# A change to a kernel

A Trainium2 kernel in Tile for eight cores. Each change is traced through the code before it is run; then its result is given, and at the end why.

## The inputs

From the reference program:

~~~python
D_MODEL = 1024
BATCH = 1
SEQ = 512
DEPTH = 2
N_A = DEPTH // 2
N_B = DEPTH - N_A
PLE_DIM = 256
SSM_WIDTH = D_MODEL
SSM_GROUP = 16
SSM_GROUPS = SSM_WIDTH // SSM_GROUP
SSM_STATE = 64
SSM_CHUNK = 128
DT_MIN = 0.001
DT_MAX = 0.1
HEAD_DIM = 64
V_DIM = 2 * HEAD_DIM
N_HEADS = D_MODEL // V_DIM
ATTN_WIDTH = N_HEADS * V_DIM
Q_BLOCK = 128
REL_BUCKETS = 32
REL_MAX_EXACT = REL_BUCKETS // 2
REL_MAX_DIST = 128
EPS = 1e-6
NEG_INF = -1e30
kernel_name = "yoco_s5_diffattn_hybrid"
_drawn_inputs = setup_float32
def setup_float32(seed: int = 0) -> dict:
    key = jax.random.key(0)
    ks = iter(jax.random.split(key, 40))
    def nrm(shape, std):
        return jax.random.normal(next(ks), shape, jnp.float32) * std
    def gain(shape):
        return 1.0 + nrm(shape, 0.02)
    E, G, P, C = SSM_WIDTH, SSM_GROUPS, SSM_STATE, SSM_GROUP
    inp = {}
    inp['x'] = nrm((BATCH, SEQ, D_MODEL), 1.0)
    inp['p'] = nrm((DEPTH, BATCH, SEQ, PLE_DIM), 1.0)
    inp['a_norm_g'] = gain((N_A, D_MODEL))
    inp['a_w_in'] = nrm((N_A, D_MODEL, 2 * E), D_MODEL ** -0.5)
    inp['a_lam_re'] = -0.5 + nrm((N_A, G, P), 0.01)
    inp['a_lam_im'] = jnp.float32(math.pi) * jnp.arange(P, dtype=jnp.float32) + nrm((N_A, G, P), 0.01)
    inp['a_log_dt'] = jax.random.uniform(next(ks), (N_A, G), jnp.float32, math.log(DT_MIN), math.log(DT_MAX))
    inp['a_b_re'] = nrm((N_A, G, P, C), (2 * C) ** -0.5)
    inp['a_b_im'] = nrm((N_A, G, P, C), (2 * C) ** -0.5)
    inp['a_c_re'] = nrm((N_A, G, C, P), 0.5)
    inp['a_c_im'] = nrm((N_A, G, C, P), 0.5)
    inp['a_d'] = nrm((N_A, E), 1.0)
    inp['a_w_glu'] = nrm((N_A, E, 2 * E), E ** -0.5)
    inp['a_w_out'] = nrm((N_A, E, D_MODEL), E ** -0.5)
    inp['kv_norm_g'] = gain((D_MODEL,))
    inp['w_k'] = nrm((D_MODEL, N_HEADS * 2 * HEAD_DIM), D_MODEL ** -0.5)
    inp['w_v'] = nrm((D_MODEL, N_HEADS * V_DIM), D_MODEL ** -0.5)
    inp['k_norm_g'] = gain((HEAD_DIM,))
    inp['b_norm_g'] = gain((N_B, D_MODEL))
    inp['b_w_in'] = nrm((N_B, D_MODEL, N_HEADS * 2 * HEAD_DIM + ATTN_WIDTH), D_MODEL ** -0.5)
    inp['b_q_norm_g'] = gain((N_B, HEAD_DIM))
    inp['b_lam_q1'] = nrm((N_B, HEAD_DIM), 0.1)
    inp['b_lam_k1'] = nrm((N_B, HEAD_DIM), 0.1)
    inp['b_lam_q2'] = nrm((N_B, HEAD_DIM), 0.1)
    inp['b_lam_k2'] = nrm((N_B, HEAD_DIM), 0.1)
    inp['b_subln_g'] = gain((N_B, V_DIM))
    inp['b_w_out'] = nrm((N_B, ATTN_WIDTH, D_MODEL), ATTN_WIDTH ** -0.5)
    inp['rel_bias'] = nrm((REL_BUCKETS, N_HEADS), 0.5)
    inp['ple_w_proj'] = nrm((DEPTH, PLE_DIM, D_MODEL), 0.5 * PLE_DIM ** -0.5)
    inp['ple_w_gate'] = nrm((DEPTH, D_MODEL, D_MODEL), D_MODEL ** -0.5)
    return inp
def setup_float32(seed=0):
    import zlib
    import numpy as np
    out = dict(_drawn_inputs(seed))
    spreads = {}
    factors = {'a_norm_g': 7.872,
     'a_lam_re': 8.0,
     'kv_norm_g': 5.733,
     'k_norm_g': 8.0,
     'b_norm_g': 5.893,
     'b_q_norm_g': 8.0,
     'b_lam_q1': 5.462,
     'b_lam_k1': 8.0,
     'b_subln_g': 8.0}
    for name, (base, spread) in spreads.items():
        noise = np.random.default_rng([zlib.crc32(name.encode()), seed]).standard_normal(out[name].shape)
        drawn = base * np.exp(spread * noise) if base else spread * noise
        out[name] = __import__('jax').numpy.asarray(drawn.astype(out[name].dtype))
    for name, factor in factors.items():
        out[name] = (out[name] * factor).astype(out[name].dtype)
    return out
def setup_inputs():
    return {k: jnp.asarray(v).astype(jnp.bfloat16) for k, v in setup_float32(0).items()}
~~~

## The kernel

This version passes the check below. Parts that the changes do not touch are left out, as marked.

~~~python
import math
import ml_dtypes
import numpy as np
import concourse.bass as bass
import concourse.tile as tile
from concourse import mybir
from concourse.replica_groups import PhysicalAddress, get_dma_mask_from_physical, logical_to_physical_core_id
F32 = mybir.dt.float32
F16 = mybir.dt.float16
BF = mybir.dt.bfloat16
A = mybir.AluOpType
AF = mybir.ActivationFunctionType
AX = mybir.AxisListType
GROUPS = [list(range(8))]
EPS = 1e-6
LAM_INIT = 0.8 - 0.6 * math.exp(-0.3)
TWO_PI = 6.283185
def input_shard_spec():
    s = ("core_a", "core_b", "hbm")
    return {
        "x": (None, s, None),
        "p": (None, None, s, None),
# ... lines 23 to 34 left out
def _bucket(rel):
    n = max(rel, 0)
    if n < 16:
        return n
    nf = np.float32(n)
    v = np.log(nf / np.float32(16)) / np.float32(math.log(128 / 16)) * np.float32(16)
    return min(16 + int(np.float32(v)), 31)
def _consts():
# ... lines 43 to 46 left out
    for x in range(640):
        rel = 511 - x
        if rel >= 0:
            oh[_bucket(rel), x] = 1
        else:
            oh[32, x] = 1
    sel = np.zeros((2, 8, 4, 128), np.float32)
# ... lines 54 to 57 left out
def kernel(tc, ins, outs):
    nc = tc.nc
    out = outs[0]
    V, S, G, PE, SP = nc.vector, nc.scalar, nc.gpsimd, nc.tensor, nc.sync
# ... lines 62 to 67 left out
    with ExitStack() as es:
        sb = es.enter_context(tc.sbuf_pool(name="sb", bufs=1))
# ... lines 70 to 72 left out
        dr = es.enter_context(tc.tile_pool(name="dr", bufs=1, space=bass.MemoryType.DRAM))
        es.enter_context(nc.allow_non_contiguous_dma(reason="small parameter layouts"))
        es.enter_context(nc.allow_low_precision(reason="fp16 activations"))
        def bank(name, shape=None, dt=F32):
            return ps.tile(shape or [128, 512], dt, name=name, tag="b")
        ET = mybir.EngineType
# ... lines 79 to 82 left out
        AG = dict(repeat="R p f -> S p R f")
        A2A = dict(rearrange="R p S f -> S p R f")
        def open_(dsts, stream):
            cm = tc.collective(replica_groups=GROUPS, shared_outs=dsts, sems=len(dsts), stream=stream)
            return cm, cm.__enter__(), dsts
        def push(opened, first, srcs, **kw):
            cm, cc, dsts = opened
            these = list(zip(dsts[first:], srcs, cc.sems[first:]))
            incs = [cc.remote_dma_broadcast_einops(d, s_, remote_sem=rs, **kw) for d, s_, rs in these]
            for (d, _, rs), inc in zip(these, incs):
                cc.wait_inc(rs, inc, acquire=[d])
        def send_(opened, srcs, between=None, **kw):
            cm, cc, dsts = opened
            incs = []
            for d, s_, rs in zip(dsts, srcs, cc.sems):
                if incs and between:
                    between()
                incs.append(cc.remote_dma_broadcast_einops(d, s_, remote_sem=rs, **kw))
            for d, rs, inc in zip(dsts, cc.sems, incs):
                cc.wait_inc(rs, inc, acquire=[d])
            cm.__exit__(None, None, None)
        xt0 = sb.tile([128, 2, 8, 4, 64], F16, name="xt0")
        yallt = sb.tile([128, 2, 8, 256], F16, name="yallt")
        yall = [yallt[:, h] for h in range(2)]
        y2a = sb.tile([128, 8, 64], F16, name="y2a")
        xallt = sb.tile([128, 4, 8, 2, 64], F16, name="xallt")
        xall = [xallt[:, i] for i in range(4)]
        stall = sb.tile([128, 8, 2, 64], F16, name="stall")
        o2a = sb.tile([128, 8, 64], F16, name="o2a")
        V1 = sb.tile([16, 128], BF, name="V1")
        ldt = sb.tile([4, 2], BF, name="ldt")
        cst = sb.tile([128, 73], F32, name="cst")
        bt = sb.tile([128, 2, 4, 16], BF, name="bt")
        ct_n = sb.tile([128, 2, 64], BF, name="ct_n")
        xo = sb.tile([64, 1024], BF, name="xo")
        idb = sb.tile([128, 128], BF, name="idb")
        SP.dma_start(out=xo[:], in_=ins["x"][0])
        S.dma_start(out=idb[:], in_=id_d[:, :])
        SP.dma_start(out=V1[0:4, :], in_=ins["a_lam_re"][0].rearrange("(q g) p -> q (g p)", g=2))
        SP.dma_start(out=V1[4:8, :], in_=ins["a_lam_im"][0].rearrange("(q g) p -> q (g p)", g=2))
        S.dma_start(out=V1[8:16, :], in_=ins["a_norm_g"][0].rearrange("(k p) -> k p", p=128))
        G.dma_start(out=ldt[:], in_=ins["a_log_dt"][0, :].rearrange("(q g) -> q g", g=2))
        G.dma_start(out=cst[:], in_=cst_d[:, :])
        c0 = open_([xt0[:, h].rearrange("p r k t -> p r (k t)") for h in range(2)], "c0")
        pid = SP.partition_id()
        wuz = sb.tile([128, 8, 2, 128], BF, name="wuz", tag="wa")
# ... lines 129 to 135 left out
        wproj = sb.tile([128, 2, 2, 1024], BF, name="wproj")
        V2 = sb.tile([20, 128], BF, name="V2")
        rb = sb.tile([33, 1], BF, name="rb")
        lv = sb.tile([1, 4, 64], BF, name="lv")
        V.memset(rb[:], -1e30)
        two = lambda ap: ap.unsqueeze(1).to_broadcast([1, 2, 64])
# ... lines 142 to 148 left out
        dum = sb.tile([128, 1], F32, name="dum")
        V.memset(dum[:], 1.0)
        dum2 = sb.tile([128, 1], F32, name="dum2")
        def preload(f):
            S.activation(dum2[:], dum[:], f)
        preload(AF.Exp)
        W = sb.tile([128, 2, 9, 2, 16, 4], F16, name="W")
        KB = sb.tile([128, 8, 128], F16, name="KB")
        XW = sb.tile([128, 2, 8, 4, 2, 16], F16, name="XW")
        id16 = sb.tile([128, 128], F16, name="id16")
        ones = sb.tile([128, 128], BF, name="ones")
        bones = sb.tile([128, 128], BF, name="bones")
        k64 = sb.tile([1, 128], BF, name="k64")
# ... lines 162 to 164 left out
        wm = sb.tile([128, 512], BF, name="wm")
        V.memset(wm[:], 0.0)
        V.memset(ones[:], 1.0)
        V.memset(k64[:], 64.0)
        mgc = sb.tile([128, 2], F32, name="mgc")
# ... lines 170 to 173 left out
        S4 = [psS.tile([128, 512], F32, name=f"S4{i}", tag=f"S4{i}") for i in range(4)]
        wbank = [S4[0][:]]
        def warm(n):
            for _ in range(n):
                PE.matmul(wbank[0], lhsT=ones[:], rhs=wm[:], start=True, stop=True)
        ncst = cst[:, 0:9]
        mcst = cst[:, 9:73]
        ssx = sb.tile([64, 1], F32, name="ssx")
        rsx = sb.tile([64, 1], F32, name="rsx")
        junk = rot.tile([128, 1024], BF, name="junk", tag="big")
        xn = sb.tile([64, 1024], F16, name="xn")
        ldw = sb.tile([4, 2, 64], BF, name="ldw")
        V.tensor_copy(ldw[:], ldt[:].unsqueeze(2).to_broadcast([4, 2, 64]))
        V.scalar_tensor_tensor(junk[0:64, :], xo[:], 1.0, xo[:], A.mult, A.mult, accum_out=ssx[:])
        vps = bank("vps", [128, 20], BF)
        warm(3)
        PE.transpose(vps[:, 0:16], V1[:], idb[0:16, 0:16])
        PE.transpose(vps[:, 16:20], ldw[:].rearrange("q g p -> q (g p)"), idb[0:4, 0:4])
        warm(6)
        pv = sb.tile([128, 20], F32, name="pv")
        V.tensor_copy(pv[:], vps[:])
        V.tensor_copy(id16[:], idb[:])
        lr, li, g_a, ld = pv[:, 0:4], pv[:, 4:8], pv[:, 8:16], pv[:, 16:20]
        dt_ = sb.tile([128, 4], F32, name="dt_")
        S.activation(dt_[:], ld, AF.Exp)
        aa = sb.tile([128, 4], F32, name="aa")
        th = sb.tile([128, 4], F32, name="th")
        na = sb.tile([128, 9, 4], F32, name="na")
        mg = sb.tile([128, 9, 4], F32, name="mg")
        MAGIC = 12582912.0
        angS = sb.tile([128, 2, 36], F32, name="angS")
        rndS = sb.tile([128, 2, 36], F32, name="rndS")
# ... lines 206 to 208 left out
        hvx = sb.tile([64, 1], F32, name="hvx")
        ntx = sb.tile([64, 1], F32, name="ntx")
# ... lines 211 to 220 left out
        V.scalar_tensor_tensor(rsx[:], ntx[:], 1.5, rsx[:], A.add, A.mult)
        V.tensor_tensor(angS[:], angS[:], rndS[:], A.subtract)
        V.scalar_tensor_tensor(ntx[:], rsx[:], rsx[:], hvx[:], A.mult, A.mult)
        S.activation(mg[:], na[:], AF.Exp)
        preload(AF.Sin)
        scS = sb.tile([128, 2, 36], F32, name="scS")
        S.activation(scS[:], angS[:], AF.Sin, scale=TWO_PI)
        t8 = sb.tile([128, 4], F32, name="t8")
        t8r = sb.tile([128, 4], F32, name="t8r")
        G.tensor_scalar(t8[:], th[:], 8.0, None, A.mult)
        G.tensor_scalar(t8r[:], t8[:], MAGIC, -MAGIC, A.add, A.add)
        G.tensor_tensor(t8[:], t8[:], t8r[:], A.subtract)
        ang = sb.tile([128, 2, 256], F32, name="ang")
        rnd = sb.tile([128, 2, 256], F32, name="rnd")
# ... lines 235 to 241 left out
        fm = sb.tile([128, 8, 4], F32, name="fm")
# ... lines 243 to 249 left out
        pw = sb.tile([128, 2, 36], F32, name="pw")
# ... lines 251 to 255 left out
        pws = sb.tile([128, 3, 9, 4], F16, name="pws")
        xh0 = [sb.tile([128, 4, 64], F16, name=f"xh0{h}") for h in range(2)]
        xtp = [bank(f"xtp{h}", [128, 4, 64], F16) for h in range(2)]
        for k in range(8):
            PE.transpose(xtp[k // 4][:, k % 4], xn[:, k * 128 : (k + 1) * 128], id16[0:64, 0:64])
        warm(3)
        V.tensor_tensor(
            xh0[0][:], xtp[0][:], g_a[:, 0:4].unsqueeze(2).to_broadcast([128, 4, 64]), A.mult
        )
        for k in range(4):
            S.mul(xh0[1][:, k], xtp[1][:, k], g_a[:, 4 + k : 5 + k])
        S.mul(pws[:, 0], Ar, 1.0 / 64)
        S.mul(pws[:, 1], Ai, -1.0 / 64)
        S.mul(pws[:, 2], Ar, -1.0 / 64)
        V.tensor_scalar(nr, Ar[:, 1], -1.0, None, A.add)
        V.tensor_tensor(f2, Ai[:, 1], li, A.mult)
# ... lines 272 to 274 left out
        V.tensor_tensor(f1, f1, f2, A.add)
        V.tensor_tensor(f3, f3, f4, A.subtract)
        V.scalar_tensor_tensor(fr, f1, 64.0, den, A.mult, A.mult)
        V.scalar_tensor_tensor(fi, f3, 64.0, den, A.mult, A.mult)
        R = sb.tile([128, 4, 2, 64], F32, name="R")
        def rot_setup():
            G.tensor_copy(
                R[:].rearrange("p q r k -> p q (r k)"),
                mg[:, 8].unsqueeze(2).to_broadcast([128, 4, 128]),
            )
            G.memset(R[:, :, :, 0:1], 0.0)
            G.tensor_tensor(ang[:, 0], ang[:, 0], rnd[:, 0], A.subtract)
        send_(c0, [xh0[h][:].rearrange("p k t -> p (k t)") for h in range(2)], between=rot_setup, **AG)
        c1 = open_(yall, "c1")
        wg = sb.tile([128, 8, 2, 128], BF, name="wg")
        pt = sb.tile([64, 2, 256], BF, name="pt")
        wout = sb.tile([128, 8, 1024], BF, name="wout", tag="wo")
        wgate = sb.tile([128, 8, 1024], BF, name="wgate", tag="wgt")
        wkv = sb.tile([128, 8, 2, 128], BF, name="wkv")
        wqz = sb.tile([128, 8, 2, 128], BF, name="wqz")
        oh = sb.tile([33, 640], BF, name="oh")
        sel = sb.tile([16, 512], BF, name="sel")
# ... lines 297 to 309 left out
        sc = sb.tile([128, 3, 4, 64], F16, name="sc")
        scf = sc[:].rearrange("p s q k -> p s (q k)")
        ctp = bank("ctp", [128, 2, 128], BF)
        for r in range(2):
            PE.transpose(ctp[0:64, r], ct_n[:, r], idb[:])
            PE.transpose(ctp[64:128, r], ct_n[:, r], idb[:])
        CP = sb.tile([128, 2, 16, 4], BF, name="CP")
        for g2 in range(2):
# ... lines 318 to 326 left out
        gg = sb.tile([128, 7, 8, 4], F32, name="gg")
# ... lines 328 to 331 left out
        V.tensor_tensor(gg[:, 6], Ai[:, 0:8], b8(fr), A.mult)
        V.tensor_tensor(gg[:, 0], gg[:, 3], gg[:, 4], A.subtract)
        V.tensor_tensor(gg[:, 1], gg[:, 5], gg[:, 6], A.add)
        V.tensor_scalar(gg[:, 2], gg[:, 1], -1.0, None, A.mult)
        TX = sb.tile([128, 4, 8, 4, 16], F16, name="TX")
        def cprod(eng, dst, coef, mat, n):
            eng.tensor_tensor(
                dst,
                coef.unsqueeze(3).to_broadcast([128, n, 4, 16]),
                mat.unsqueeze(1).to_broadcast([128, n, 4, 16]),
                A.mult,
            )
        def cadd(eng, dst, T, r):
            for g2 in range(2):
                pr = slice(64 * g2, 64 * g2 + 64)
                eng.tensor_tensor(
                    dst[pr, r, :, :, g2].rearrange("p n q c -> p (n q) c"),
                    T[pr, 2 * r].rearrange("p n q c -> p (n q) c"),
                    T[pr, 2 * r + 1].rearrange("p n q c -> p (n q) c"),
                    A.add,
                )
        XS = sb.tile([128, 2, 8, 128], F16, name="XS")
        def xs_transpose(xp, r, n0, n1):
            for n in range(n0, n1):
                PE.transpose(xp[:, n - n0], XW[:, r, n].rearrange("p q g c -> p (q g c)"), id16[:])
        def wprod(eng, dst, coef, mat):
            eng.tensor_tensor(
                dst,
                coef.unsqueeze(2).to_broadcast([128, 9, 16, 4]),
                mat.unsqueeze(1).to_broadcast([128, 9, 16, 4]),
                A.mult,
            )
        def wadd(eng, r):
            for g2 in range(2):
                pr = slice(64 * g2, 64 * g2 + 64)
                eng.tensor_tensor(
                    W[pr, r, :, g2].rearrange("p n c q -> p n (c q)"),
                    TW[pr, 2 * r].rearrange("p n c q -> p n (c q)"),
                    TW[pr, 2 * r + 1].rearrange("p n c q -> p n (c q)"),
                    A.add,
                )
        TW = sb.tile([128, 4, 9, 16, 4], F16, name="TW", tag="wb")
# ... lines 374 to 382 left out
        wprod(V, TW[:, 2], pws[:, 2], CP[:, 1])
        warm(4)
        pu = bank("pu")
        def pu_half(h):
            for k in range(4 * h, 4 * h + 4):
                PE.matmul(pu[:], lhsT=wuz[:, k, 0], rhs=xt0[:, k // 4, :, k % 4], start=k == 0, stop=k == 7)
        u = sb.tile([128, 8, 64], F16, name="u")
        pu_half(0)
        xp0 = bank("xp0", [128, 8, 128], F16)
        xs_transpose(xp0, 0, 0, 8)
        S.copy(XS[:, 0], xp0[:])
        pu_half(1)
        V.tensor_copy(u[:], pu[:].rearrange("p (k j) -> p j k", j=8))
        xp1 = [bank(f"xp1{h}", [128, 4, 128], F16) for h in range(2)]
        for h in range(2):
            xs_transpose(xp1[h], 1, 4 * h, 4 * h + 4)
# ... lines 399 to 402 left out
        for r in range(2):
            for j in range(8):
                for q in range(4):
                    rows = slice(32 * q, 32 * q + 32)
                    PE.matmul(
                        S4[q][:, r * 64 : r * 64 + 64],
                        lhsT=XS[rows, r, 7 - j],
                        rhs=u[rows, j],
# ... lines 411 to 413 left out
        Sv = sb.tile([128, 4, 2, 64], F16, name="Sv")
        for q in range(4):
            S.copy(Sv[:, q].rearrange("p r k -> p (r k)"), S4[q][:, 0:128])
        preload(AF.Gelu_apprx_tanh)
        P1 = sb.tile([128, 4, 2, 64], F16, name="P1")
        P2 = sb.tile([128, 4, 2, 64], F16, name="P2")
        gt = sb.tile([128, 4, 2, 64], F16, name="gt")
        H = sb.tile([128, 4, 2, 64], F16, name="H")
        Q1 = sb.tile([128, 4, 2, 64], F16, name="Q1")
        Q2 = sb.tile([128, 4, 2, 64], F16, name="Q2")
        def hv(t_, h):
            return t_[:, 2 * h : 2 * h + 2]
        def fl(t_, h):
            return hv(t_, h).rearrange("p q r k -> p (q r k)")
        def rotate(d1, d2, src, h):
            sch = sc[:, :, 2 * h : 2 * h + 2]
            V.tensor_tensor(hv(d2, h)[:, :, 0], hv(src, h)[:, :, 1], sch[:, 0], A.mult)
            V.tensor_tensor(hv(d2, h)[:, :, 1], hv(src, h)[:, :, 0], sch[:, 2], A.mult)
            V.tensor_tensor(
                hv(d1, h), hv(src, h), sch[:, 1].unsqueeze(2).to_broadcast([128, 2, 2, 64]), A.mult
            )
# ... lines 435 to 440 left out
        rotate(Q1, Q2, gt, 0)
        V.tensor_tensor(hv(H, 0), hv(Q1, 0), hv(Q2, 0), A.subtract)
        rotate(Q1, Q2, gt, 1)
        V.tensor_tensor(hv(H, 1), hv(Q1, 1), hv(Q2, 1), A.subtract)
        vp2 = bank("vp2", [128, 20], BF)
        PE.transpose(vp2[:], V2[:], idb[0:20, 0:20])
        pv2 = sb.tile([128, 20], F32, name="pv2")
        S.copy(pv2[:], vp2[:])
        g_kv, g_b = pv2[:, 0:8], pv2[:, 8:16]
        g_sub, g_q, g_k, dcol = (pv2[:, 16 + i : 17 + i] for i in range(4))
        pz = bank("pz")
        def pz_part(k0, k1):
            for k in range(k0, k1):
                PE.matmul(pz[:], lhsT=wuz[:, k, 1], rhs=xt0[:, k // 4, :, k % 4], start=k == 0, stop=k == 7)
        pz_part(0, 5)
        kp = bank("kp", [128, 8, 32])
        for q in range(4):
            for r in range(2):
# ... lines 459 to 469 left out
        did = sb.tile([128, 128], F16, name="did")
        G.tensor_scalar(did[:], id16[:], dcol, None, A.mult)
        G.tensor_tensor(KB[:, 0], KB[:, 0], did[:], A.add)
        tz = sb.tile([128, 512], F32, name="tz", tag="f2a")
        S.activation(tz[:], pz[:], AF.Tanh, scale=0.5)
        yp = bank("yp", [128, 8, 64])
        for tau in range(8):
            PE.matmul(
                yp[:, tau:8], lhsT=KB[:, tau], rhs=u[:, 0 : 8 - tau], start=tau == 0, stop=False,
                skip_group_check=True,
            )
        for q2 in range(2):
            for r in range(2):
                for j in range(8):
                    for q in (2 * q2, 2 * q2 + 1):
                        PE.matmul(
                            yp[32 * q : 32 * q + 32, j, 1:64],
                            lhsT=W[:, r, j + 1, :, :, q].rearrange("p g c -> p (g c)"),
                            rhs=H[:, q, r, 0:63],
                            start=False,
                            stop=(q2 == 1 and r == 1 and j == 7),
                            skip_group_check=True,
                        )
        y = [sb.tile([128, 256], F16, name=f"y{h}") for h in range(2)]
# ... lines 494 to 499 left out
        zz = sb.tile([128, 512], F32, name="zz", tag="f2b")
        V.scalar_tensor_tensor(zz[:], tz[:], 1.0, pz[:], A.add, A.mult)
        def transpose_own(dst, src, n, ident, dt, scale=1.0):
            tp = bank("tpo", [128, n, 64], dt)
            for k in range(n):
                PE.transpose(tp[:, k], src[:, k * 128 : (k + 1) * 128], ident[0:64, 0:64])
            S.mul(dst, tp[:], scale)
        xoT = sb.tile([128, 8, 64], BF, name="xoT")
        transpose_own(xoT[:], xo[:], 8, idb, BF)
        pTt = []
        for l in range(2):
            pT = sb.tile([128, 2, 64], BF, name=f"pT{l}")
            transpose_own(pT[:], pt[:, l], 2, idb, BF, scale=1.0 - 0.5 * l)
            pTt.append(pT)
        pp = sb.tile([128, 8, 64], F16, name="pp")
        ppt = [sb.tile([128, 512], F16, name=f"ppt{l}") for l in range(2)]
        def ple_proj(l):
            pps = bank("pps", [128, 8, 64])
            for c in range(8):
                for k in range(2):
                    PE.matmul(
                        pps[:, c],
                        lhsT=wproj[:, l, k, c * 128 : (c + 1) * 128],
                        rhs=pTt[l][:, k],
                        start=k == 0,
                        stop=k == 1,
                    )
            S.mul(pp[:], pps[:], 0.5)
        def ple_tok(l, o_):
            for k in range(2):
                for a in range(2):
                    PE.matmul(
                        o_[64 * a : 64 * a + 64, :], lhsT=pTt[l][:, k],
                        rhs=wproj[:, l, k, 512 * a : 512 * a + 512], start=k == 0, stop=k == 1,
                    )
            S.mul(ppt[l][:], o_, 0.5 + 0.5 * l)
        warm(3)
        line = sb.tile([128, 640], BF, name="line")
        for h in range(2):
            lp = bank("lp", [128, 320])
            PE.matmul(
                lp[:], lhsT=rb[:].to_broadcast([33, 128]), rhs=oh[:, 320 * h : 320 * h + 320],
                start=True, stop=True,
            )
            S.copy(line[:, 320 * h : 320 * h + 320], lp[:])
# ... lines 545 to 547 left out
        scr = dr.tile([128 * 640], BF, name="scr")
        TB = sb.tile([128, 512], BF, name="TB")
        skew = scr[127 : 127 + 128 * 639].rearrange("(p f) -> p f", f=639)[:, 0:512]
        lp2 = sb.tile([1, 2, 64], F32, name="lp2")
        V.tensor_tensor(lp2[:], lv[:, 0::2], lv[:, 1::2], A.mult)
        lse = sb.tile([1, 2], F32, name="lse")
        V.reduce_sum(lse[:], lp2[:], axis=AX.X)
        gsub = sb.tile([128, 1], F32, name="gsub")
        V.tensor_scalar(gsub[:], g_sub, 0.5 * (1.0 - LAM_INIT), None, A.mult)
        gq8 = sb.tile([128, 1], F32, name="gq8")
        V.tensor_scalar(gq8[:], g_q, 0.125, None, A.mult)
        y2 = sb.tile([128, 8, 64], F16, name="y2")
        y2f = y2[:].rearrange("p s f -> p (s f)")
        for h in range(2):
            pgb = bank("pgb", [128, 256])
            pga = bank("pga", [128, 256])
            for k in range(8):
                PE.matmul(pgb[:], lhsT=wg[:, k, 1], rhs=yall[h][:, k], start=k == 0, stop=k == 7)
            for k in range(8):
                PE.matmul(pga[:], lhsT=wg[:, k, 0], rhs=yall[h][:, k], start=k == 0, stop=k == 7)
            tb = rot.tile([128, 256], F32, name="tb")
# ... lines 569 to 572 left out
        ple_proj(0)
        ple_tok(0, bank("ppk")[:])
        warm(2)
        send_(c2, [y2[:]], **A2A)
        c3 = open_(
# ... lines 578 to 583 left out
        SP.dma_start(out=scr[:].rearrange("(p f) -> p f", f=640), in_=line[:])
        SP.dma_start(out=wkv[:, :, 0, :], in_=ins["w_k"].rearrange("(k p) n -> p k n", p=128))
        bwin = ins["b_w_in"][0].rearrange("(k p) n -> p k n", p=128)
        SP.dma_start(out=wqz[:, :, 0], in_=bwin[:, :, bass.ds(pid * 128, 128)])
        wkvf = sb.tile([128, 8, 2, 128], F16, name="wkvf")
        wqzf = sb.tile([128, 8, 2, 128], F16, name="wqzf", tag="wb")
        def square64(sq, xs, h):
            S.activation(sq[:, 4 * h : 4 * h + 4], xs, AF.Square)
        def sumsq64(sp_, sq, h):
            for c in range(4 * h, 4 * h + 4):
                PE.matmul(sp_[:], lhsT=ones[:], rhs=sq[:, c], start=c == 0, stop=c == 7)
        def meansq64(sp_, name):
            ms = sb.tile([128, 64], F32, name=name + "ms")
            V.tensor_scalar(ms[:], sp_[:], 1.0 / 1024, EPS, A.mult, A.add)
            return ms
        def mm64(o_, w, act, c0, c1):
            for c in range(c0, c1):
                for k in range(8):
                    PE.matmul(
                        o_[:, c - c0],
                        lhsT=w[:, k, c * 128 : (c + 1) * 128],
                        rhs=act[:, k],
                        start=False,
                        stop=k == 7,
                        skip_group_check=True,
                    )
        def layer_tail(res, wo, act, wgt, name, middle):
            x1 = sb.tile([128, 8, 64], F16, name=name + "x1", tag="tx1")
            sq = sb.tile([128, 8, 64], BF, name=name + "sq1", tag="tsq")
            nss = bank(name + "ss", [128, 1])
            for h in range(2):
                cs = slice(4 * h, 4 * h + 4)
                po = bank(name + "po", [128, 4, 64])
                res(po, h)
                mm64(po, wo, act, 4 * h, 4 * h + 4)
                square64(sq, po[:], h)
                V.tensor_copy(x1[:, cs], po[:])
            def sums(h):
                for c in range(4 * h, 4 * h + 4):
                    for a in range(2):
                        PE.matmul(
                            nss[64 * a : 64 * a + 64], lhsT=sq[:, c], rhs=ones[:, 0:1], start=c == 0, stop=c == 7
                        )
            sums(0)
            pg = [bank(name + f"pg{i}", [128, 256]) for i in range(2)]
            def gate(k0, k1, i):
                for k in range(k0, k1):
                    for a in range(2):
                        PE.matmul(
                            pg[i][64 * a : 64 * a + 64], lhsT=x1[:, k],
                            rhs=wgt[:, k, 512 * a + 256 * i : 512 * a + 256 * i + 256],
                            start=k == 0, stop=k == 7,
                        )
# ... lines 637 to 642 left out
            ms, hv_, rs, nt_ = (sb.tile([128, 1], F32, name=name + nm) for nm in ("ms", "hv", "rs", "nt"))
# ... lines 644 to 649 left out
            ths = [rot.tile([128, 256], F16, name=name + "th", tag="tth") for _ in range(2)]
# ... lines 651 to 653 left out
        def gated(l, th, i):
            V.tensor_tensor(th[:], th[:], ppt[l][:, 256 * i : 256 * i + 256], A.mult)
        x2a = sb.tile([128, 2, 2, 2, 64], F16, name="x2a")
        x2t = [x2a[:, i].rearrange("p c a t -> p (c a) t") for i in range(2)]
        kt = lambda k: 4 * (k % 2) + k // 2
        xp = sb.tile([128, 8, 64], F16, name="xp", tag="txp")
        def res_a(po, h):
            PE.matmul(
                po[:].rearrange("p c t -> p (c t)"), lhsT=idb[:],
                rhs=xoT[:, 4 * h : 4 * h + 4].rearrange("p c t -> p (c t)"), start=True, stop=False, skip_group_check=True,
            )
        def res_b(po, h):
            for i in range(2):
                PE.matmul(
                    po[:, 2 * i : 2 * i + 2], lhsT=id16[:], rhs=x2a[:, i, :, h], start=i == 0, stop=False,
                    skip_group_check=True,
                )
        ths = layer_tail(
            res_a, wout, y2a, wgate, "A",
            lambda x1: G.tensor_tensor(xp[:], x1[:], pp[:], A.add),
        )
        warm(1)
        for i in range(2):
            gated(0, ths[i], i)
        for i in range(2):
            tx = bank("tx", [128, 2, 2, 64])
            for c in range(2):
                PE.matmul(
                    tx[:, c].rearrange("p a t -> p (a t)"), lhsT=ths[i][:, 128 * c : 128 * c + 128], rhs=id16[:],
                    start=c == 0, stop=c == 1, skip_group_check=True,
                )
            for c in range(2):
                V.tensor_tensor(x2a[:, i, c], tx[:, c], xp[:, 2 * i + c :: 4], A.add)
        push(c3, 0, [x2a[:, i // 2, i % 2].rearrange("p a t -> p (a t)") for i in range(4)], **AG)
        def fold(eng, dst, src, g, i, h):
            kv = lambda t: t.rearrange("p (a h c) i n -> p h a c i n", a=2, h=2)[:, h, :, :, i]
            eng.tensor_tensor(
                kv(dst[:]), kv(src[:]),
                g.rearrange("p (a h c) -> p h a c", a=2, h=2)[:, h].unsqueeze(3).to_broadcast([128, 2, 2, 128]),
                A.mult,
            )
        sq2 = sb.tile([128, 8, 64], BF, name="sq2", tag="tsq")
        n2ss = bank("n2ss", [128, 64])
        for h in range(2):
            square64(sq2, x2t[h], h)
            sumsq64(n2ss, sq2, h)
        preload(AF.Sqrt)
        fold(V, wkvf, wkv, g_kv, 0, 0)
        fold(V, wqzf, wqz, g_b, 0, 0)
        ms2 = meansq64(n2ss, "n2")
        iv2 = sb.tile([128, 64], F32, name="iv2")
        st = sb.tile([128, 2, 64], F16, name="st")
        V.reciprocal(iv2[:], ms2[:])
        V.tensor_scalar(st[:, 1].bitcast(BF), ms2[:], EPS, None, A.mult)
        S.activation(st[:, 0], iv2[:], AF.Sqrt)
        S.copy(wkv[0:1, 0, 1, 0:1], st[0:1, 0, 0:1])
        SP.dma_start(out=wkv[:, :, 1, :], in_=ins["w_v"].rearrange("(k p) n -> p k n", p=128))
        SP.dma_start(out=TB[:], in_=skew)
        SP.dma_start(out=wqz[:, :, 1], in_=bwin[:, :, bass.ds(pid * 128 + 1024, 128)])
        push(c3, 4, [st[:].rearrange("p s t -> p (s t)")], **AG)
        c3[0].__exit__(None, None, None)
        c4 = open_([o2a[:]], "c4")
        r2all = stall[:, :, 0]
        e2row = stall[0:1, :, 1].bitcast(BF)
        fold(V, wkvf, wkv, g_kv, 0, 1)
        fold(V, wqzf, wqz, g_b, 0, 1)
        e2c = sb.tile([1, 512], BF, name="e2c")
        V.tensor_copy(e2c[:].rearrange("o (r t) -> o r t", r=8), e2row)
        order = [kt(k) for k in range(8)]
        def fold_k(dst, src, g, ks):
            for k in ks:
                G.tensor_scalar(dst[:, k, 1], src[:, k, 1], g[:, k : k + 1], None, A.mult)
        fold_k(wkvf, wkv, g_kv, order[0:5])
        wout2 = sb.tile([128, 8, 1024], BF, name="wout2", tag="wo")
        wgate2 = sb.tile([128, 8, 1024], BF, name="wgate2", tag="wgt")
        SP.dma_start(out=wout2[:], in_=ins["b_w_out"][0].rearrange("(k p) n -> p k n", p=128))
        SP.dma_start(out=wproj[:, 1], in_=ins["ple_w_proj"][1].rearrange("(k p) n -> p k n", p=128))
        SP.dma_start(out=wgate2[:], in_=ins["ple_w_gate"][1].rearrange("(k p) n -> p k n", p=128))
        o2 = sb.tile([128, 8, 64], F16, name="o2")
        o2f = o2[:].rearrange("p s f -> p (s f)")
        stt, scr_ps = {}, {}
        lo, hi, al = slice(0, 256), slice(256, 512), slice(0, 512)
        pk, pq = bank("pk"), bank("pq")
        sqs = [sb.tile([128, 512], BF, name=nm + "sq") for nm in "kq"]
        raw = [sb.tile([128, 512], F32, name=nm + "raw", tag=t) for nm, t in (("k", "f2a"), ("q", "f2b"))]
        for h in range(4):
            for i, (o_, w) in enumerate(((pk, wkvf), (pq, wqzf))):
                for k in range(2):
                    PE.matmul(
                        o_[:], lhsT=w[:, kt(2 * h + k), 0], rhs=xall[h][:, :, k],
                        start=h + k == 0, stop=h == 3 and k == 1,
                    )
                if h == 3:
                    S.activation(sqs[i][:], o_[:], AF.Square)
        def proj(o_, w, k0, k1):
            for k in range(k0, k1):
                PE.matmul(o_[:], lhsT=w[:, kt(k), 1], rhs=xall[k // 2][:, :, k % 2], start=k == 0, stop=k == 7)
        kqss = bank("kqss", [128, 16])
        for t in range(4):
            PE.matmul(
                kqss[:, 4 * t : 4 * t + 4], lhsT=e2c[:, 128 * t : 128 * t + 128], rhs=k64[:, 0:4], start=t == 0,
                stop=False, skip_group_check=True,
            )
        def kq_sums(i):
            for t in range(4):
                PE.matmul(
                    kqss[:, 4 * t + 2 * i : 4 * t + 2 * i + 2], lhsT=sqs[i][:, 128 * t : 128 * t + 128],
                    rhs=bones[:, 0:128:64], start=False, stop=True, skip_group_check=True,
                )
        ivn = [sb.tile([128, 8], F32, name=f"ivn{i}") for i in range(2)]
        rn = [sb.tile([128, 8], F32, name=f"rn{i}") for i in range(2)]
        rhl = [sb.tile([128, 2, 8], BF, name=f"rhl{i}") for i in range(2)]
        rTs = [sb.tile([16, 128], BF, name=f"rTs{i}") for i in range(2)]
        kT = sb.tile([128, 512], F16, name="kT")
        qT = sb.tile([128, 512], F16, name="qT")
        rT = bank("rT", [16, 2, 128], BF)
        pvt = bank("pvt")
        vT = sb.tile([128, 8, 64], F16, name="vT")
        def rnorm_inv(i):
            V.reciprocal(
                ivn[i][:].rearrange("p (t c) -> p t c", t=4),
                kqss[:].rearrange("p (t i c) -> p t i c", t=4, i=2)[:, :, i],
            )
            S.activation(rhl[i][:, 0], ivn[i][:], AF.Sqrt, scale=64.0)
            S.activation(rn[i][:], ivn[i][:], AF.Sqrt, scale=64.0)
        def rspread(i):
            V.tensor_tensor(rhl[i][:, 1], rn[i][:], rhl[i][:, 0], A.subtract)
            PE.transpose(rT[:, i], rhl[i][:].rearrange("p h n -> p (h n)"), idb[:])
            V.tensor_copy(rTs[i][:], rT[:, i])
        def rrows(i):
            for t in range(4):
                PE.matmul(
                    S4[2 + i][:, 128 * t : 128 * t + 128],
                    lhsT=sel[:, 128 * t : 128 * t + 128], rhs=rTs[i][:], start=True, stop=True,
                )
        def score_bias(St, b):
            for c in range(2):
                PE.matmul(
                    St[c], lhsT=idb[:], rhs=TB[:, 384 - 128 * b : 512], start=True, stop=False, skip_group_check=True
                )
        St3 = [S4[c][:] for c in range(2)]
        St2 = [S4[2 + c][:, 0:384] for c in range(2)]
        V.tensor_scalar(raw[0][:], pk[:], g_k, None, A.mult)
        kq_sums(0)
        rnorm_inv(0)
        warm(1)
        kq_sums(1)
        rnorm_inv(1)
        S.mul(raw[1][:], pq[:], gq8[:])
        S.activation(lse[:], lse[:], AF.Exp)
        rspread(0)
        proj(pvt, wkvf, 0, 1)
        rspread(1)
        rrows(0)
        proj(pvt, wkvf, 1, 2)
        rrows(1)
        proj(pvt, wkvf, 2, 3)
        score_bias(St3, 3)
        V.tensor_tensor(kT[:], raw[0][:], S4[2][:], A.mult)
        for hs in (hi, lo):
            V.tensor_tensor(qT[:, hs], raw[1][:, hs], S4[3][:, hs], A.mult)
        nl1 = sb.tile([1, 1], F32, name="nl1")
        nl2 = sb.tile([1, 2], BF, name="nl2")
        nlam = sb.tile([128, 1], F32, name="nlam")
        G.tensor_tensor(nl1[:], lse[:, 1:2], lse[:, 0:1], A.subtract)
        G.tensor_scalar(nl1[:], nl1[:], -LAM_INIT, None, A.add)
        G.tensor_copy(nl2[:, 0:1], nl1[:])
        G.tensor_tensor(nl2[:, 1:2], nl1[:], nl2[:, 0:1], A.subtract)
        fold_k(wkvf, wkv, g_kv, order[5:8])
        for k in order[0:5]:
            S.mul(wqzf[:, k, 1], wqz[:, k, 1], g_b[:, k : k + 1])
        fold_k(wqzf, wqz, g_b, order[5:8])
        def scores(St, b):
            n = 128 * (b + 1)
            qs = slice(128 * b, 128 * b + 128)
            for c in range(2):
                d_ = slice(64 * c, 64 * c + 64)
                PE.matmul(St[c], lhsT=qT[d_, qs], rhs=kT[d_, 0:n], start=False, stop=True, skip_group_check=True)
            scr_ps[b] = St
        scores(St3, 3)
        proj(pvt, wkvf, 3, 4)
        score_bias(St2, 2)
        scores(St2, 2)
        proj(pvt, wkvf, 4, 6)
        pvb = bank("pvb")
        pv_ = pvb[:].bitcast(F16)[:, 0:512].rearrange("p (t d) -> p t d", t=4)
        vv = sb.tile([128, 4, 128], F16, name="vv")
        z_ = sb.tile([128, 8, 64], F32, name="z_")
        zf = z_[:].rearrange("p r t -> p (r t)")
        e_ = sb.tile([128, 512], F32, name="e_", tag="f2c")
        zz2 = sb.tile([128, 512], F32, name="zz2")
        SM = sb.tile([128, 4, 2], F32, name="SM")
        RR = sb.tile([128, 4, 2], F32, name="RR")
        rat = sb.tile([128, 4], F32, name="rat")
        SSO = sb.tile([128, 6, 4], F32, name="SSO")
        def exps(b):
            n = 128 * (b + 1)
            nm, St = stt[b], scr_ps[b]
            E = sb.tile([128, 2, n], F16, name=f"E{b}")
            for c in range(2):
                S.activation(
                    E[:, c], St[c], AF.Exp, bias=nm[:, c : c + 1], accum_out=SM[:, b, c : c + 1]
                )
            stt[b] = E
        dg = [sb.tile([128, 128], BF, name=f"dg{b}") for b in range(4)]
        tps = {}
        def first_term(b):
            E = stt[b]
            tps[b] = S4[0 if b % 2 else 2][:].rearrange("p (k q) -> p k q", k=4)
            for kb in range(b + 1):
                PE.matmul(
                    tps[b][:, kb], lhsT=E[:, 0, 128 * kb : 128 * kb + 128], rhs=id16[:], start=kb == 0, stop=False,
                    skip_group_check=True,
                )
        def second_term(b):
            E = stt[b]
            V.tensor_tensor(rat[:, b : b + 1], SM[:, b, 0:1], nlam[:], A.mult)
            V.reciprocal(RR[:, b, 1:2], SM[:, b, 1:2])
            V.tensor_scalar(dg[b][:], idb[:], RR[:, b, 1:2], rat[:, b : b + 1], A.mult, A.mult)
            for kb in range(b + 1):
                PE.matmul(
                    tps[b][:, kb], lhsT=E[:, 1, 128 * kb : 128 * kb + 128], rhs=dg[b][:], start=False, stop=True,
                    skip_group_check=True,
                )
        def pt_copy(b, copy):
            stt[b] = rot.tile([128, 4, 128], BF, name="PT")
            copy(stt[b][:, 0 : b + 1], tps[b][:, 0 : b + 1])
        def pv_mm(b):
            for kb in range(b + 1):
                PE.matmul(op[b], lhsT=stt[b][:, kb], rhs=vv[:, kb], start=kb == 0, stop=kb == b)
        def squares(b):
            sq = rot.tile([128, 128], BF, name="osq")
            S.activation(sq[:], op[b], AF.Square, accum_out=SSO[:, 0, b : b + 1])
        s1 = [bank("s10"), bank("s11")]
        pz2 = bank("pz2")
        St1 = [s1[c][:, 0:256] for c in range(2)]
        St0 = [s1[c][:, 256:384] for c in range(2)]
        op = {3: S4[1][:, 0:128], 2: S4[3][:, 0:128], 1: pvb[:, 256:384], 0: s1[1][:, 384:512]}
        for b, St in ((1, St1), (0, St0)):
            score_bias(St, b)
            scores(St, b)
        proj(pvt, wkvf, 6, 8)
        nlp = pvb[:, 384:385]
        for i in range(2):
            PE.matmul(nlp, lhsT=ones[0:1, :], rhs=nl2[:, i : i + 1], start=i == 0, stop=i == 1)
        def max_part(b, c):
            if c == 0:
                stt[b] = sb.tile([128, 2], F32, name=f"nm{b}")
            V.tensor_reduce(stt[b][:, c : c + 1], scr_ps[b][c], axis=AX.X, op=A.max, negate=True)
        max_part(3, 0)
        max_part(3, 1)
        exps(3)
        max_part(2, 0)
        max_part(2, 1)
        exps(2)
        max_part(1, 0)
        max_part(1, 1)
        exps(1)
        proj(pz2, wqzf, 0, 5)
        V.tensor_copy(nlam[:], nlp[:])
        first_term(3)
        second_term(3)
        max_part(0, 0)
        max_part(0, 1)
        exps(0)
        first_term(2)
        second_term(2)
        V.tensor_tensor(vT[:], pvt[:].rearrange("p (r t) -> p r t", r=8), r2all, A.mult)
        proj(pz2, wqzf, 5, 8)
        for t in range(4):
            PE.transpose(pv_[:, t], vT[:, 2 * t : 2 * t + 2].rearrange("p r t -> p (r t)"), id16[:])
        pt_copy(3, V.tensor_copy)
        S.copy(vv[:], pv_)
        first_term(1)
        second_term(1)
        pt_copy(2, S.copy)
        first_term(0)
        second_term(0)
        V.tensor_tensor(z_[:], pz2[:].rearrange("p (r t) -> p r t", r=8), r2all, A.mult)
        S.activation(e_[:], zf, AF.Tanh, scale=0.5)
        G.tensor_scalar(e_[:], e_[:], 1.0, gsub[:], A.add, A.mult)
        G.tensor_tensor(zz2[:], e_[:], zf, A.mult)
        pv_mm(3)
        pv_mm(2)
        squares(3)
        squares(2)
        pt_copy(1, V.tensor_copy)
        pt_copy(0, V.tensor_copy)
        pv_mm(1)
        pv_mm(0)
        squares(1)
        squares(0)
        ss_, el, l0, r_, hs_, ns_ = (SSO[:, i] for i in range(6))
        V.tensor_copy(l0, SM[:, :, 0])
        V.scalar_tensor_tensor(el, l0, EPS, l0, A.mult, A.mult)
        warm(4)
        V.scalar_tensor_tensor(l0, ss_, 1.0 / 128, el, A.mult, A.add)
        V.tensor_scalar(r_.bitcast(I32), l0.bitcast(I32), -0.5, 1597463007.0, A.mult, A.add)
        V.tensor_scalar(hs_, l0, -0.5, None, A.mult)
        for _ in range(2):
            V.tensor_tensor(ns_, r_, r_, A.mult)
            V.tensor_tensor(ns_, ns_, hs_, A.mult)
            V.scalar_tensor_tensor(r_, ns_, 1.5, r_, A.add, A.mult)
        on = sb.tile([128, 4, 128], F16, name="on")
        for b in (0, 1, 2, 3):
            if b % 2:
                S.mul(on[:, b], op[b], r_[:, b : b + 1])
            else:
                V.tensor_scalar(on[:, b], op[b], r_[:, b : b + 1], None, A.mult)
        oT = [bank(f"oT{h}", [128, 2, 128], F16) for h in range(2)]
        for b in range(4):
            PE.transpose(oT[b // 2][:, b % 2], on[:, b], id16[:])
        for h in range(2):
            qs = slice(256 * h, 256 * h + 256)
            V.tensor_tensor(o2f[:, qs], oT[h][:].rearrange("p b q -> p (b q)"), zz2[:, qs], A.mult)
        send_(c4, [o2[:]], **A2A)
        tpf = S4[2][:]
        ple_tok(1, tpf)
        warm(3)
        fallt = sb.tile([128, 2, 8, 256], BF, name="fallt", tag="wa2")
        fall = [fallt[:, i] for i in range(2)]
        gather = [tc.collective(replica_groups=GROUPS, shared_outs=fall, sems=2, stream="c5")]
        gather.append(gather[0].__enter__())
        xpt = sb.tile([128, 512], F16, name="xpt")
        def flip(x1):
            for c in range(4):
                for a in range(2):
                    PE.matmul(
                        tpf[64 * a : 64 * a + 64, 128 * c : 128 * c + 128], lhsT=x1[:, 4 * a + c], rhs=id16[:],
                        start=False, stop=True, skip_group_check=True,
                    )
            S.copy(xpt[:], tpf)
        ths = layer_tail(res_b, wout2, o2a, wgate2, "B", flip)
        for i in range(2):
            gated(1, ths[i], i)
            V.tensor_tensor(fall[i][:, 0], ths[i][:], xpt[:, 256 * i : 256 * i + 256], A.add)
        c5 = gather[1]
        for arm in tc.SwitchCoreId([ET.Pool], n=128):
            rank = arm.logical % 8
            first = arm.logical - rank
            chip = [logical_to_physical_core_id(first + r) for r in range(8)]
            to = PhysicalAddress.from_phys(chip[0])
            masks = [get_dma_mask_from_physical(c, chip[0]) for c in chip]
            if rank == 0:
                c5.wait_entry_barrier(synchronizes=fall)
                for f, sem in zip(fall, c5.sems):
                    c5.wait_inc(sem, sum(m.bit_count() for m in masks[1:]), acquire=[f[:]])
            else:
                for f, sem in zip(fall, c5.sems):
                    c5.remote_dma(
# ... lines 1004 to 1015 left out
~~~

## The check

Each version is built for the chip and then run in the instruction-level simulator with its race detector on. The run must end, and the outputs must be finite and agree with the reference within bounds. A version can fail by a data race, a semaphore race, a deadlock, NaN or inf, wrong values, a read of memory that it has not written, or a refusal by the build. The simulator fills memory that was never written with NaN and refuses most reads of bytes that still belong to an earlier tile. Tile gives a tile its slot at its first write; tiles of one tag take their slots in the order in which the code first writes them, while other ready work may be reordered; a deadlock over slots is found when the kernel is built.

## Change 1, to the kernel above

~~~diff
--- before.py
+++ after.py
@@ -789,40 +789,37 @@
         def score_bias(St, b):
             for c in range(2):
                 PE.matmul(
-                    St[c], lhsT=idb[:], rhs=TB[:, 384 - 128 * b : 512], start=True, stop=False, skip_group_check=True
+                    St[c], lhsT=idb[:], rhs=TB[:, 384 - 128 * b : 512], start=b > 1 or (b == 1 and c == 0), stop=False,
+                    skip_group_check=True,
                 )
         St3 = [S4[c][:] for c in range(2)]
         St2 = [S4[2 + c][:, 0:384] for c in range(2)]
-        V.tensor_scalar(raw[0][:], pk[:], g_k, None, A.mult)
         kq_sums(0)
         rnorm_inv(0)
-        warm(1)
+        V.tensor_scalar(raw[0][:, lo], pk[:, lo], g_k, None, A.mult)
+        warm(3)
+        S.mul(raw[0][:, hi], pk[:, hi], g_k)
         kq_sums(1)
         rnorm_inv(1)
         S.mul(raw[1][:], pq[:], gq8[:])
         S.activation(lse[:], lse[:], AF.Exp)
+        score_bias(St3, 3)
         rspread(0)
         proj(pvt, wkvf, 0, 1)
         rspread(1)
         rrows(0)
-        proj(pvt, wkvf, 1, 2)
         rrows(1)
-        proj(pvt, wkvf, 2, 3)
-        score_bias(St3, 3)
         V.tensor_tensor(kT[:], raw[0][:], S4[2][:], A.mult)
         for hs in (hi, lo):
             V.tensor_tensor(qT[:, hs], raw[1][:, hs], S4[3][:, hs], A.mult)
+        fold_k(wkvf, wkv, g_kv, order[5:8])
+        for k in order[0:4]:
+            S.mul(wqzf[:, k, 1], wqz[:, k, 1], g_b[:, k : k + 1])
+        fold_k(wqzf, wqz, g_b, order[4:8])
         nl1 = sb.tile([1, 1], F32, name="nl1")
-        nl2 = sb.tile([1, 2], BF, name="nl2")
+        onesf = sb.tile([1, 128], F32, name="onesf")
+        G.memset(onesf[:], 1.0)
         nlam = sb.tile([128, 1], F32, name="nlam")
-        G.tensor_tensor(nl1[:], lse[:, 1:2], lse[:, 0:1], A.subtract)
-        G.tensor_scalar(nl1[:], nl1[:], -LAM_INIT, None, A.add)
-        G.tensor_copy(nl2[:, 0:1], nl1[:])
-        G.tensor_tensor(nl2[:, 1:2], nl1[:], nl2[:, 0:1], A.subtract)
-        fold_k(wkvf, wkv, g_kv, order[5:8])
-        for k in order[0:5]:
-            S.mul(wqzf[:, k, 1], wqz[:, k, 1], g_b[:, k : k + 1])
-        fold_k(wqzf, wqz, g_b, order[5:8])
         def scores(St, b):
             n = 128 * (b + 1)
             qs = slice(128 * b, 128 * b + 128)
@@ -831,10 +828,8 @@
                 PE.matmul(St[c], lhsT=qT[d_, qs], rhs=kT[d_, 0:n], start=False, stop=True, skip_group_check=True)
             scr_ps[b] = St
         scores(St3, 3)
-        proj(pvt, wkvf, 3, 4)
         score_bias(St2, 2)
         scores(St2, 2)
-        proj(pvt, wkvf, 4, 6)
         pvb = bank("pvb")
         pv_ = pvb[:].bitcast(F16)[:, 0:512].rearrange("p (t d) -> p t d", t=4)
         vv = sb.tile([128, 4, 128], F16, name="vv")
@@ -859,7 +854,7 @@
         tps = {}
         def first_term(b):
             E = stt[b]
-            tps[b] = S4[0 if b % 2 else 2][:].rearrange("p (k q) -> p k q", k=4)
+            tps[b] = S4[0 if b % 2 else 1][:].rearrange("p (k q) -> p k q", k=4)
             for kb in range(b + 1):
                 PE.matmul(
                     tps[b][:, kb], lhsT=E[:, 0, 128 * kb : 128 * kb + 128], rhs=id16[:], start=kb == 0, stop=False,
@@ -884,23 +879,24 @@
         def squares(b):
             sq = rot.tile([128, 128], BF, name="osq")
             S.activation(sq[:], op[b], AF.Square, accum_out=SSO[:, 0, b : b + 1])
-        s1 = [bank("s10"), bank("s11")]
+        s1 = bank("s1")
         pz2 = bank("pz2")
-        St1 = [s1[c][:, 0:256] for c in range(2)]
-        St0 = [s1[c][:, 256:384] for c in range(2)]
-        op = {3: S4[1][:, 0:128], 2: S4[3][:, 0:128], 1: pvb[:, 256:384], 0: s1[1][:, 384:512]}
-        for b, St in ((1, St1), (0, St0)):
+        St1 = [s1[:, 256 * c : 256 * c + 256] for c in range(2)]
+        St0 = [S4[2 + c][:, 384:512] for c in range(2)]
+        op = {3: S4[3][:, 0:128], 2: S4[3][:, 128:256], 1: S4[2][:, 0:128], 0: S4[2][:, 128:256]}
+        for b, St in ((0, St0), (1, St1)):
             score_bias(St, b)
             scores(St, b)
-        proj(pvt, wkvf, 6, 8)
+        proj(pvt, wkvf, 1, 8)
+        proj(pz2, wqzf, 0, 4)
         nlp = pvb[:, 384:385]
-        for i in range(2):
-            PE.matmul(nlp, lhsT=ones[0:1, :], rhs=nl2[:, i : i + 1], start=i == 0, stop=i == 1)
         def max_part(b, c):
             if c == 0:
                 stt[b] = sb.tile([128, 2], F32, name=f"nm{b}")
             V.tensor_reduce(stt[b][:, c : c + 1], scr_ps[b][c], axis=AX.X, op=A.max, negate=True)
         max_part(3, 0)
+        V.scalar_tensor_tensor(nl1[:], lse[:, 1:2], -LAM_INIT, lse[:, 0:1], A.add, A.subtract)
+        PE.matmul(nlp, lhsT=onesf[:], rhs=nl1[:], start=True, stop=True)
         max_part(3, 1)
         exps(3)
         max_part(2, 0)
@@ -909,7 +905,6 @@
         max_part(1, 0)
         max_part(1, 1)
         exps(1)
-        proj(pz2, wqzf, 0, 5)
         V.tensor_copy(nlam[:], nlp[:])
         first_term(3)
         second_term(3)
@@ -919,7 +914,7 @@
         first_term(2)
         second_term(2)
         V.tensor_tensor(vT[:], pvt[:].rearrange("p (r t) -> p r t", r=8), r2all, A.mult)
-        proj(pz2, wqzf, 5, 8)
+        proj(pz2, wqzf, 4, 8)
         for t in range(4):
             PE.transpose(pv_[:, t], vT[:, 2 * t : 2 * t + 2].rearrange("p r t -> p (r t)"), id16[:])
         pt_copy(3, V.tensor_copy)
~~~

### Trace

1. Hunks in order.
 - `score_bias`: `start=True` becomes `start=b > 1 or (b == 1 and c == 0)`; PSUM banks of St0 to St3.
 - `raw[0]`: now written in halves, `lo` by V and `hi` by S, both from `pk`; `warm(1)` becomes `warm(3)` on S4[0].
 - `score_bias(St3, 3)` moves ahead of `rspread(0)`; the `proj(pvt, ...)` pieces 1 to 8 move behind the scores.
 - The folds move ahead of `nl1`, with the split of `wqzf` at 4 instead of 5; `nl2` and four G ops go; `onesf` (F32, [1,128]) arrives.
 - `first_term`: even b moves from S4[2] to S4[1].
 - `s10`/`s11` become one bank `s1` (tag "b"); St0 moves to `S4[2 + c][:, 384:512]`; `op` moves to S4[3] and S4[2]; the loop runs b=0 first.
 - `proj(pz2, ...)` is split 0-4 and 4-8, and the first part moves earlier; `nlp` becomes a single F32 matmul from `nl1`.

2. Start flags, b=3: `3 > 1` gives True for c=0 and 1, into S4[0] and S4[1]. `warm(3)` writes all of S4[0] earlier in PE order. Could a later `warm` wipe the bias before `scores(St3, 3)`? The next one printed is `warm(4)`, after `squares(0)`. `rrows` writes only `S4[2 + i]`, and the `rT` and `pvt` matmuls go to "b" banks. The bias in S4[0:2] survives. TB is filled by `SP.dma_start(out=TB[:], in_=skew)`, far earlier.

3. b=2: True for both c, columns 0:384 of S4[2] and S4[3]. These were fully written by `rrows`, so the bits of columns 384:512 were set. The Trainium skill's PSUM page states that a matmul with the first flag clears the bits of the whole 2 KiB bank over the quadrants written. The output has 128 partitions, so columns 384:512 lose their bits too.

4. b=0, c=0 and 1: start False into `S4[2 + c][:, 384:512]`. Does it add onto the old `rrows` values? After step 3 the bits there are clear, and `scores(St2, 2)` sets only 0:384. The bias therefore overwrites and sets bits; `scores(St0, 0)` then adds, with `n = 128` and `TB[:, 384:512]` of 128 columns. This rests on St2's bias going first. It stands first in the code; both write one tensor and one bank, and MATMULs complete in program order on PE. Could the scheduler hoist St0's bias? Both biases wait for the same V reads of S4[2]/S4[3] (`kT`, `qT`), so neither is ready before the other, and the same-bank pair is kept in queue order. It holds.

5. b=1: c=0 has start True on `s1[:, 0:256]`, clearing all of bank `s1`; c=1 has start False on 256:512 and finds clear bits, so it overwrites. `scores(St1, 1)` then adds, n=256 each. The reverse would be a fault: a True at c=1 before c=0's scores would lose c=0's bias. The expression avoids that.

6. Reads of St0. Does anything write S4[2] or S4[3] between its scores and `exps(0)`? `first_term(3)` goes to S4[0] and `first_term(2)` to S4[1], with three blocks 0:384. The first writers of S4[3] are `pv_mm(3)` and `pv_mm(2)`, after `exps(0)` in the code, and same-bank accesses by two engines are serialised. Columns 384:512 are read out by then.

7. `tps` banks. b=3: S4[0], last read by `exps(3)` (St3[0]); b=2: S4[1], last read by `exps(3)` (St3[1]). b=1: S4[0], after `pt_copy(3, V.tensor_copy)`; b=0: S4[1], after `pt_copy(2, S.copy)`. Each reuse follows its evacuation in the code, so a write-after-read dependency orders it. Within b, `start=kb == 0` clears the bank once, later kb overwrite and the second term adds; no other group is open in S4[0] or S4[1].

8. `op` pairs share a bank. `pv_mm(3)` completes four matmuls into S4[3][:, 0:128]; then `pv_mm(2)` starts at 128:256 and clears the first group's bits, not its data. Group 3 is already complete, so nothing is lost, provided the groups do not interleave. PE takes them in code order in one tensor and bank. b=1 then b=0 in S4[2] go the same way.

9. Collisions: `on` for b=0 (V) and b=1 (S) both read S4[2], and b=2, b=3 both read S4[3]. The Trainium skill says two readers on one bank and quadrant collide as well. Each pair lies within one tensor, where same-bank accesses of different engines are serialised, so time is lost and no collision follows. `tpf = S4[2][:]` is written by `ple_tok(1, tpf)` after those reads. The halves of `pk` read by V and S close by the same ordering.

10. Slots of tag "b". First writes: pk, pq, kqss, rT, pvt, s1, pz2, pvb, oT0, oT1. The pool's count is in left-out lines; S4 takes four of eight banks, so at most four. With four: pvt, s1, pz2 and pvb take the slots of pk, pq, kqss and rT as these come free: pk after sqs[0] and both halves of raw[0], pq after raw[1]'s read, kqss after the last `rnorm_inv`, rT after its copies. None of those releases needs a matmul that comes after the new tile's first write. Live together are pvt, s1, pz2, pvb, exactly four. oT0 and oT1 come after `vT`, `exps(1)`, `z_` and `vv` have released theirs. No cycle.

11. Folds against `proj`. `proj` uses `kt(k)`, and `order[k] = kt(k)`. `wkvf`: order 0:5 earlier and 5:8 here, all before `proj(pvt, wkvf, 1, 8)`. `wqzf`: 0:4 on S, 4:8 on G; `proj(pz2, wqzf, 0, 4)` then `4, 8`. Eight terms each, k=0 starts, k=7 stops. Complete.

12. The lambda path. V computes (lse1 − LAM_INIT) − lse0, equal to the removed `tensor_tensor` plus add. `lse` is exponentiated by `S.activation(lse[:], lse[:], AF.Exp)` before it. Both tensors sit on partition 0. `onesf` is memset on G before use; the matmul has K=1, M=128, N=1, both operands F32, output `pvb[:, 384:385]` F32. Is an F32 stationary operand legal? The PE loads fp32 weights as part of the matmul; only a separate load is barred. The pieces of `nl2` are used nowhere printed. The value lands on all 128 partitions, and `V.tensor_copy(nlam[:], nlp[:])` reads it before `second_term(3)`. The transposes into `pv_` touch F32 columns 0:256 only, and the value is copied out beforehand.

13. `raw[0]`: columns 0:256 by V and 256:512 by S cover all 512 before `kT` reads them; `g_k` is a [128,1] F32 scalar, the same form as `gq8[:]` in `S.mul(raw[1][:], pq[:], gq8[:])`. `kq_sums(0)` needs `sqs[0]` and the `e2c` matmuls, not `raw[0]`.

14. Weighing: no step ended in a fault. The riskiest new access is St0's bias without a start flag in columns 384:512 of S4[2] and S4[3]; `score_bias(St2, 2)`, whose start clears those whole banks beforehand, closes it. Remaining doubt lies with the unseen pool count and the builder's treatment of the one F32 matmul. The forecast is that the version passes.

Verdict before the run: it passes the check (chance of passing: 85 in 100).

### Result

The version failed with a data race.

~~~text
concourse.bass_interp.WorkerRaceCondition: Worker process crashed during simulation: 1 (exit code 1), 2 (exit code 1), 3 (exit code 1), 4 (exit code 1), 5 (exit code 1), 6 (exit code 1), 7 (exit code 1), 8 (exit code 1)
Worker 1 raised bass_rust.PsumBankConflict: PSUM bank conflict (core 0): PE WRITE(s1_1058) and the earlier PE WRITE(s1_1058) both use PSUM bank 1, partitions 0-31, and nothing orders them: the earlier instruction is PE instruction #924 and engine PE is only synchronized with PE instructions through #898. PSUM collision: two Tensor Engine matmuls from different row tiles (stationary operands at SBUF partitions 0 and 64, tiling mode 64x128) write the same PSUM bank quadrant (partitions 0-127 and 0-127) without ordering. The PE array runs different row tiles of one tiling mode concurrently; on tr [cut]
Prior Instruction I-1066 :  PE Matmult out=[dt.float32@s1_1058_set:[[512, 128], [1, 256]]] in=[dt.float16@kT_978_set:[[512, 64], [1, 256]], dt.float16@qT_979_set+128:[[512, 64], [1, 128]]] start_tensor_calc=False stop_tensor_calc=True tile_size=(64, 128) tile_position=(0, 0) ldweights=False  layer=timed_kernel
Current Instruction I-1067 :  PE Matmult out=[dt.float32@s1_1058_set+256:[[512, 128], [1, 256]]] in=[dt.float16@kT_978_set+32768:[[512, 64], [1, 256]], dt.float16@qT_979_set+32896:[[512, 64], [1, 128]]] start_tensor_calc=False stop_tensor_calc=True tile_size=(64, 128) tile_position=(64, 0) ldweights=False  update:S[PE_88]+=4 layer=timed_kernel
Prior Instruction Traceback:
File "kernel.py", line 889, in kernel
scores(St, b)
File "kernel.py", line 828, in scores
PE.matmul(St[c], lhsT=qT[d_, qs], rhs=kT[d_, 0:n], start=False, stop=True, skip_group_check=True)
~~~

## Trying a fix

The message names two PE writes of s1 that nothing orders: I-1066, `scores(St1, 1)` with c=0 into columns 0:256 from partitions 0-63, and I-1067, c=1 into 256:512 from partitions 64-127. These are row tiles (0, 0) and (64, 0) of mode 64x128, which run concurrently; the message is cut after that. Queue order is not enough. The diff line `St1 = [s1[:, 256 * c : 256 * c + 256] for c in range(2)]` put both in one bank. The repair gives each c a bank of its own. Columns 0:256 of `pvb` are free until the transposes into `pv_`, which follow `exps(1)`, so no extra slot is taken. The c=1 bias then opens its own bank and needs start True. St0, St2 and St3 already separate c by bank.

~~~diff
--- before.py
+++ after.py
@@ -790,5 +790,5 @@
             for c in range(2):
                 PE.matmul(
-                    St[c], lhsT=idb[:], rhs=TB[:, 384 - 128 * b : 512], start=b > 1 or (b == 1 and c == 0), stop=False,
+                    St[c], lhsT=idb[:], rhs=TB[:, 384 - 128 * b : 512], start=b > 0, stop=False,
                     skip_group_check=True,
                 )
@@ -882,5 +882,5 @@
         s1 = bank("s1")
         pz2 = bank("pz2")
-        St1 = [s1[:, 256 * c : 256 * c + 256] for c in range(2)]
+        St1 = [s1[:, 0:256], pvb[:, 0:256]]
         St0 = [S4[2 + c][:, 384:512] for c in range(2)]
         op = {3: S4[3][:, 0:128], 2: S4[3][:, 128:256], 1: S4[2][:, 0:128], 0: S4[2][:, 128:256]}
~~~

Each row tile of `scores(St1, 1)` now writes its own bank. The first write of `pvb` moves ahead of `pz2`, but the four live tiles stay pvt, s1, pvb and pz2. The start of `nlp` clears only bits, after St1[1] is complete. The new risk is the K=1 `nlp` matmul sharing a bank with the 64-row score. A pass is likely. Chance of passing: 84 in 100.

The patched version passed the check.

The run confirms that one bank per c ends the reported conflict, and the check found no second fault behind it; the patched version was not run on a chip. The slot count of tag "b" stands in left-out lines, so it is the passing build, not the printed code, that shows the earlier first write of `pvb` causes no deadlock over slots. The patch cures the fault. It gives up the single bank for St1: `pvb` is first written earlier, and `nlp` shares that bank with St1[1], so `max_part(1, 1)` and the `nlp` matmul are kept apart by order. No other printed place needs mending.

## Why change 1 failed

The deciding rule stands in the message and on the Trainium skill's PSUM page: matmuls from different row tiles of one tiling mode must not write one bank and quadrant at the same time, and program order on PE does not prevent it. Disjoint columns do not help.

Before the change, c=0 lay in `s10` and c=1 in `s11`.

A chip would be harmed: the skill page measured such pairs as error 1004 at four or more fp32 columns per matmul, far fewer than these write.

The trace in hindsight. Step 5 is where the fault was missed. What it says of the start flags holds, but it examined `s1` only for them and did not ask whether the two `scores(St1, 1)` matmuls could run at once. It never set `d_ = slice(64 * c, 64 * c + 64)` beside the new shared bank.

Step 9 looked for collisions but only where V or S takes part, not PE against PE. Step 4's general ground, MATMULs completing in program order, does not cover row tiles, and Tile gives two TensorE instructions queue order only; for St0 no row-tile clash arises between the two c, because they lie in S4[2] and S4[3].

Step 14 named the St0 bias as riskiest, the wrong place.

To carry over. When a change merges two matmul outputs into one PSUM bank, compare the start partitions of their stationary operands: different row tiles of one tiling mode that write the same quadrant of that bank with nothing ordering them can collide there, even on disjoint columns.
